# A change to a kernel

A Trainium2 kernel in raw Bass. Each change is traced through the code before it is run; then its result is given, and at the end why.

## The inputs

From the reference program:

~~~python
D_MODEL = 1024
BATCH = 1
SEQ = 256
DEPTH = 2
CTX_LEN = 256
GRID_W = 64
N_MIXERS = 2
N_HEADS = 8
HEAD_DIM = 64
V_DIM = 2 * HEAD_DIM
QK_WIDTH = N_HEADS * 2 * HEAD_DIM
V_WIDTH = N_HEADS * V_DIM
ROPE_THETA = 10000.0
ROPE_PAIRS = HEAD_DIM // 4
N_FOURIER_GROUPS = 4
FOURIER_GROUP = D_MODEL // N_FOURIER_GROUPS
D_FF = 2816
N_MOD = 9
Q_BLOCK = 128
EPS = 1e-6
N_ATTN_LAYERS = (DEPTH + N_MIXERS - 1) // N_MIXERS
N_FOURIER_LAYERS = DEPTH // N_MIXERS
DEPTH_2 = 1
CHUNK = 64
SB_BLOCK = 128
SB_HEADS = 8
SB_HEAD_DIM = 64
SB_WIDTH = SB_HEADS * SB_HEAD_DIM
RET_HEADS = 8
RET_QK_DIM = 64
RET_V_DIM = 128
RET_QK_WIDTH = RET_HEADS * RET_QK_DIM
RET_V_WIDTH = RET_HEADS * RET_V_DIM
IN_COLS = 3 * SB_WIDTH + 2 * RET_QK_WIDTH + 2 * RET_V_WIDTH
N_BRANCHES = 2
ROPE_BASE = 10000.0
N_GROUPS = 4
EXPERTS_PER_GROUP = 4
N_EXPERTS = N_GROUPS * EXPERTS_PER_GROUP
TOP_K_IN_GROUP = 2
D_FF_EXPERT = 512
_drawn_inputs = setup_inputs
def setup_inputs(seed=0):
    out = dict(first_inputs(seed))
    for name, value in second_inputs(seed + 1).items():
        if name != "x":
            out[name + "_2"] = value
    return out
def setup_inputs(seed=0):
    import zlib
    import numpy as np
    out = dict(_drawn_inputs(seed))
    spreads = {}
    factors = {'attn_q_g': 3.68,
     'attn_k_g': 4.026,
     'attn_lam_q1': 3.816,
     'attn_lam_k1': 5.071,
     'attn_lam_q2': 3.929,
     'attn_lam_k2': 8.0,
     'norm_mix_g_2': 2.679,
     'b_gate_2': 6.304,
     'ret_norm_g_2': 5.062,
     'norm_ffn_g_2': 3.184,
     'b_group_router_2': 4.149,
     'b_expert_router_2': 4.061,
     'norm_final_g_2': 2.841}
    for name, (base, spread) in spreads.items():
        noise = np.random.default_rng([zlib.crc32(name.encode()), seed]).standard_normal(out[name].shape)
        drawn = base * np.exp(spread * noise) if base else spread * noise
        out[name] = __import__('jax').numpy.asarray(drawn.astype(out[name].dtype))
    for name, factor in factors.items():
        out[name] = (out[name] * factor).astype(out[name].dtype)
    return out
~~~

## The kernel

This version passes the check below. Parts that the changes do not touch are left out, as marked.

~~~python
from contextlib import ExitStack
import numpy as np
import concourse.bass as bass
from concourse import mybir
F32 = mybir.dt.float32
F32R = mybir.dt.float32r
ALU = mybir.AluOpType
ACT = mybir.ActivationFunctionType
AX_X = mybir.AxisListType.X
P = 128
D = 1024
KD = D // P
SEQ = 256
CTX = 256
BOTH = SEQ + CTX
X_COLS = slice(CTX, BOTH)
D_FF = 2816
N_MOD = 9
EPS = 1e-6
U = 4
HEADS = 8
LAM_INIT = 0.2
THIRDS = (8, 8, 6)
MOD_W = 256
MOD_UNITS = N_MOD * D // MOD_W
MOD_NEED = 2 * D // MOD_W
MOD_FIRST = 3 * D // MOD_W
# ... lines 28 to 34 left out
ROW_BATCH = 4
QUAD_LAG = 6
QUADS = MOD_JOBS // ROW_TILES
GATE_ROWS_AT = {3: 8, 4: 9, 6: 10, 7: 11}
BATCH_COPY_AT = {7: 2, 19: 3, 35: 4, 51: 5, 63: 6}
BATCH_TURN_AT = {10: 2, 22: 3, 38: 4, 54: 5, 66: 6}
# ... lines 41 to 46 stand in the diff
EXP_FF = 512
BIG = 1e30
SLOTS = 5 * P
SLOTS_FIRST = 2 * P
# ... lines 51 to 61 left out
EARLY_HEADS = 6
# ... lines 63 to 101 left out
def make_constants():
    c = np.zeros((P, N_CONST), np.float32)
    def put(name, a):
        at, n = CONST[name]
# ... lines 106 to 116 left out
        for dst in range(P):
# ... lines 118 to 121 left out
    before = (i[:, None] < i[None, :]).astype(np.float32)
# ... lines 123 to 134 left out
    pos = np.where((j < 32)[:, None], (t // 64)[None, :], (t % 64)[None, :]).astype(np.float32)
    ang = (pos * freq16[j % 16][:, None]).astype(np.float32)
    put("cosA", np.cos(ang.astype(np.float64)))
    put("sinA", np.sin(ang.astype(np.float64)))
    freq32 = (np.float32(10000.0) ** (-(np.arange(32, dtype=np.float32)) / 32)).astype(np.float32)
    ang = (t[None, :].astype(np.float32) * freq32[i % 32][:, None]).astype(np.float32)
    put("cosB", np.cos(ang.astype(np.float64)))
    put("sinB", np.sin(ang.astype(np.float64)))
    gamma = 1.0 - 2.0 ** (-5.0 - np.arange(HEADS, dtype=np.float64))
# ... lines 144 to 152 stand in the diff
    rows = np.concatenate([np.arange(SLOTS), np.arange(4), 256 + P * np.arange(4), np.arange(3) , [0]])
# ... lines 154 to 164 stand in the diff
        table[name] = (r, rounds, nk)
        r += rounds
    return table
def stream():
    def ffn(name):
        for t, size in enumerate(THIRDS):
            yield f"{name}.up{t}", 2 * size // U, KD
            yield f"{name}.down{t}", KD // U, size
    yield from ffn("l0f1")
# ... lines 174 to 192 left out
def build(nc, t, out):
    ph = phases()
# ... lines 195 to 198 left out
    with ExitStack() as ctx:
# ... lines 200 to 214 left out
        xs = sb("xs", KD * BOTH)
# ... lines 216 to 224 left out
        modc = sb("modc", 3 * 72)
# ... lines 226 to 233 left out
        sq = sb("sq", 2 * BOTH)
        sqsum = sb("sqsum", BOTH)
        rs = sb("rs", BOTH)
        rv_at = place[0]
        rv_ = sb("rv_", BOTH)
        rstd = sb("rstd", BOTH)
# ... lines 240 to 243 left out
        hhi = sb("hhi", KD * BOTH, F32R)
        hlo = sb("hlo", KD * BOTH, F32R)
# ... lines 246 to 265 left out
        A = At(region)
        QKW = SEQ + BOTH
# ... lines 268 to 285 left out
        oT = sb("oT", HEADS * SEQ, at=A.at)
        A.at += 4 * HEADS * SEQ
# ... lines 288 to 296 stand in the diff
        sbv = A("sbv", 2 * 512)
        rq = A("rq", 4 * SEQ)
        rk = A("rk", 4 * SEQ)
        rvt = A("rvt", 2 * D)
# ... lines 301 to 308 left out
        A = At(region)
# ... lines 310 to 327 left out
        ps = ctx.enter_context(nc.psum_tensor("ps", [P, 8 * 512], F32))
        def bank(b, n=512, first=0, parts=slice(0, P)):
            return ps[parts, 512 * b + first:512 * b + first + n]
# ... lines 331 to 335 left out
        evacuated = sem("evacuated")
# ... lines 337 to 350 left out
        sq_ready = sem("sq_ready")
        sq_used = sem("sq_used")
        sq_summed = sem("sq_summed")
        f_ready = sem("f_ready")
        var_ready = sem("var_ready")
        rstd_ready = sem("rstd_ready")
# ... lines 357 to 409 left out
        def y_done(p):
# ... lines 411 to 421 left out
        def const(name, cols_=None):
            at, n = CONST[name]
            return cst[:, at:at + (n if cols_ is None else cols_)]
# ... lines 425 to 433 left out
        def row_unit(m):
# ... lines 435 to 437 left out
            dst = mod_early[4 + j] if j < 4 else modw[:, (j - 4) * KD * MOD_W:(j - 3) * KD * MOD_W]
            return 1, MOD_UNITS - MOD_LATE + j, dst, slot_landed[j], 32
        def chunk(x, c, width=None, part=slice(0, BOTH)):
            width = width or (NORM_W if x is nhi or x is nlo else BOTH)
            w = (part.stop if part.stop is not None else width) - (part.start or 0)
            return x[:, bass.ds(c * width + (part.start or 0), w)]
# ... lines 444 to 465 left out
        FOURIER_NORM = 4
        LATE_HIDDEN = sum(THIRDS)
# ... lines 468 to 474 stand in the diff
            at = 72 * c + 24 * s
            return modc[:, at:at + KD].unsqueeze(2).to_broadcast([P, KD, SHIFT_COLS])
        S = {}
# ... lines 478 to 481 left out
        for name in ("in_lam", "v_done", "qk_summed", "in_dft", "in_dec0", "in_dec1", "in_router", "router_scaled",
# ... lines 483 to 515 left out
        def _(sp):
# ... lines 517 to 570 left out
            def ffn(name, w_gu, w_d, mods=False):
                at = 0
                for th, size in enumerate(THIRDS):
                    r0, rounds, _ = ph[f"{name}.up{th}"]
                    cuts = MOD_CUTS[th] if mods else (0, rounds)
                    for i0, i1 in zip(cuts, cuts[1:]):
                        if r0 + i0 == 0:
                            continue
                        def up(i):
                            for u in range(U):
                                slab(i + r0, u, KD, cols_of(w_gu, 2 * i + (at + u // 2 + (D_FF // P if u % 2 else 0))))
                                if mods:
                                    mod_load(i + r0, u, r0 + i0)
                        if i1 - i0 > 1:
                            with sp.Fori(i0, i1) as i:
                                up(i)
                        else:
                            up(i0)
                    r0, rounds, _ = ph[f"{name}.down{th}"]
                    for i in range(rounds):
                        for u in range(U):
                            c = U * i + u
                            slab(r0 + i, u, size, k128(w_d[at * P:(at + size) * P, :])[:, :, c * P:(c + 1) * P])
                            if mods:
                                mod_load(r0 + i, u, r0 + i)
                    at += size
# ... lines 597 to 606 left out
            def late_units(js):
                for j in js:
                    if j == 4:
                        sp.wait_ge(mod_jobs, MOD_JOBS)
                    l, m, dst, landed_, _ = row_unit(MOD_FIRST + j)
                    mod_unit(l, m, dst[:, :], landed_)
            sp.wait_ge(slab_done, U * ph["l0f1.down2"][0])
# ... lines 614 to 622 left out
            sp.wait_ge(evacuated, 4 * ph["k"][0])
            sp.wait_ge(mod_first_done, len(BATCH_BANK))
            for i, name in enumerate(("attn_lam_q1", "attn_lam_k1", "attn_lam_q2", "attn_lam_k2")):
                sp.dma_start(lamv[:, 64 * i:64 * i + 64], t[name][0:1, :].to_broadcast([P, 64])).then_inc(S["in_lam"], 16)
            sp.dma_start(half_rows[:, :], t["half_rows"]).then_inc(S["in_lam"], 16)
            plain("v", w, 2 * KD)
            plain("wo", t["attn_w_o"][0], 0)
            ffn("l0f2", t["ffn2_w_gu"][0], t["ffn2_w_d"][0])
            sp.wait_ge(evacuated, 4 * ph["l0f2.up0"][0])
# ... lines 632 to 637 stand in the diff
                plain(name, w, c0)
            def decay_load(h):
                if h >= 2:
# ... lines 641 to 648 left out
            sp.wait_ge(evacuated, 4 * ph["sbq"][0])
# ... lines 650 to 653 left out
            sp.dma_start(rbias[:, 0:4], t["b_group_router_2"][0:1, :].to_broadcast([P, 4])).then_inc(S["in_router"], 16)
            sp.dma_start(rbias[:, 4:20], t["b_expert_router_2"][0:1, :].to_broadcast([P, 16])).then_inc(S["in_router"], 16)
# ... lines 656 to 662 left out
            sp.dma_start(gfin[:, :], t["norm_final_g_2"].rearrange("(a n) -> a n", a=1).to_broadcast([P, D])).then_inc(S["in_router"], 16)
# ... lines 664 to 686 left out
        def _(act):
# ... lines 688 to 733 left out
            def row_copy(batch):
# ... lines 735 to 740 left out
                nc.scalar.activation(row_buffer(batch), bank(BATCH_BANK[batch], MOD_W), ACT.Copy).then_inc(mod_rows_copied, 1)
            def hidden_pair(r, p, T, j, split0, split1):
# ... lines 743 to 745 left out
                act.wait_ge(evacuated, U * r + 2 * p + 2)
                nc.scalar.activation(chunk(hhi, j, part=tok(T)), hf[:, p * BOTH:p * BOTH + T], ACT.Copy).then_inc(hhi_ready, 1)
# ... lines 748 to 753 stand in the diff
            def hidden_pair_late(r, p, h, j, split0, split1):
                act.wait_ge(evacuated, U * r + 2 * p + 2)
                nc.scalar.activation(sg[:, p * BOTH:p * BOTH + SEQ], nt[:, p * BOTH:p * BOTH + SEQ], ACT.Silu, bias=bcol[:, 2 * p:2 * p + 1]).then_inc(sg_ready, 1)
                split0()
                act.wait_ge(f_ready, h + 1)
                nc.scalar.activation(chunk(hhi, j, part=X_COLS), hf[:, p * BOTH:p * BOTH + SEQ], ACT.Copy).then_inc(hhi_ready, 1)
                split1()
            h_at = [0]
            def ffn(name, T, squares=None, mods=False, late=None):
                for th, size in enumerate(THIRDS):
                    key = f"{name}.up{th}"
                    r0, rounds, nk = ph[key]
                    def up(i, last):
                        n_k = next_nk(key) if last else nk
                        for p in range(2):
                            def split(u):
                                split_hi(i + (r0 + 1), u, n_k)
                                if mods:
                                    mod_scale(i + r0, u, r0)
                            if T == SEQ:
                                hidden_pair_late(i + r0, p, 2 * i + (h_at[0] + p), 2 * i + p, lambda: split(2 * p), lambda: split(2 * p + 1))
                                continue
                            hidden_pair(i + r0, p, T, 2 * i + p, lambda: split(2 * p), lambda: split(2 * p + 1))
                            if mods and U * (r0 + i) + 2 * p + 1 in BATCH_COPY_AT:
                                row_copy(BATCH_COPY_AT[U * (r0 + i) + 2 * p + 1])
                    if mods:
                        for i in range(rounds):
                            up(i, i == rounds - 1)
                    else:
                        run(act, rounds, up)
                    if T == SEQ:
                        h_at[0] += size
                    plain(f"{name}.down{th}", squares=squares if th == len(THIRDS) - 1 else None,
                          mods=0 if mods and th < len(THIRDS) - 1 else None, late=late if th == len(THIRDS) - 1 else None,
                          side=(lambda c: row_copy(BATCH_COPY_AT[U * ph[f"{name}.down{th}"][0] + c])
                                if U * ph[f"{name}.down{th}"][0] + c in BATCH_COPY_AT else None) if mods else None)
            def square(s, T, k, after):
                if after:
                    act.wait_ge(evacuated, after)
                if k == 1 and s:
                    act.wait_ge(sq_summed, s)
                if k >= 2:
                    act.wait_ge(sq_used, (KD - 1) * s + k - 1)
                nc.scalar.activation(sq[:, (k % 2) * BOTH:(k % 2) * BOTH + T], chunk(xs, k, part=tok(T)), ACT.Square).then_inc(sq_ready, 1)
# ... lines 798 to 820 stand in the diff
                return s, lambda k: acol[:, 24 * c + 8 * part + k:24 * c + 8 * part + k + 1], (c, part)
            act.dma_start(cst[:, 0:N_CONST_FIRST], t["consts"][:, 0:N_CONST_FIRST]).then_inc(in_const, 16)
            for dst, src in vector_rows():
                act.dma_start(dst, src).then_inc(in_vec, 16)
# ... lines 825 to 839 left out
            def first_hi(k):
                if k == 0:
                    act.wait_ge(first_gain, 1)
                src = x_rstd[k // 4][:, k % 4 * BOTH:(k % 4 + 1) * BOTH]
                for c in range(2):
                    at = CTX * (1 - c)
                    ins = nc.scalar.activation(chunk(nhi, k, part=slice(at, at + SEQ)), src[:, at:at + SEQ], ACT.Identity,
                                               bias=modc[:, 72 * c + k:72 * c + k + 1], scale=acol[:, 24 * c + k:24 * c + k + 1])
# ... lines 848 to 857 left out
            def qk_square(n):
# ... lines 859 to 862 left out
                if n < HEADS:
                    src, dst = qk[:, h * QKW + SEQ:(h + 1) * QKW], sq[:, (h % 2) * BOTH:(h % 2 + 1) * BOTH]
                else:
                    src, dst = qk[:, h * QKW:h * QKW + SEQ], sq[:, (h % 2) * BOTH:(h % 2) * BOTH + SEQ]
# ... lines 867 to 880 left out
            def keep_v(c, half):
# ... lines 882 to 885 left out
                dst = vv[:, 2 * half * D:2 * (half + 1) * D].rearrange("p (t n) -> p t n", t=2)[:, :, c * 2 * P:(c + 1) * 2 * P]
# ... lines 887 to 893 left out
            def exps(n):
# ... lines 895 to 897 left out
                for c in range(2):
                    ti = 2 * (n % 2) + c
                    nc.scalar.activation(ee[:, ti * BOTH:(ti + 1) * BOTH], bank(4 + ti), ACT.Exp, bias=mx[:, ti:ti + 1],
                                         scale=0.125, accum_out=rsum[:, ti:ti + 1]).then_inc(S["exp_done"], 1)
            def turned_copy(n):
# ... lines 903 to 906 left out
                dst = aTs[h % 2][:, :].rearrange("p (k n) -> p k n", k=4)[:, :, q * P:(q + 1) * P]
# ... lines 908 to 914 left out
            def o_hi(h):
                act.wait_ge(S["on_full"], h + 1)
                nc.scalar.activation(chunk(nhi, h, part=slice(0, SEQ)), oT[:, h * SEQ:(h + 1) * SEQ], ACT.Copy).then_inc(S["on_hi"], 1)
            last = 2 * HEADS - 1
# ... lines 919 to 938 left out
                o_hi(h)
            plain("wo", squares=(2, SEQ), late=mod_late(2, 0, 2))
# ... lines 941 to 954 stand in the diff
            norm_root(6, SEQ)
            def rows_hi(k):
                act.wait_ge(nt_ready, scaled_before(6) + k + 1)
                nc.scalar.activation(chunk(nhi, k, part=slice(0, SEQ)), nt[:, (k % 2) * BOTH:(k % 2) * BOTH + SEQ], ACT.Copy).then_inc(nhi_ready, 1)
            plain("sbq", side=rows_hi)
            plain("sbk", side=lambda c: rows_hi(U + c))
            def beside(T):
                for c in range(4):
                    if T == SBO_AT[c]:
                        act.wait_ge(S["sbo_done"], c + 1)
                        nc.scalar.activation(chunk(nhi, c, part=X_COLS), bank(6, SEQ), ACT.Copy).then_inc(S["sb_hi"], 1)
                for c in range(4):
                    if T == Z_AT[c]:
# ... lines 968 to 972 left out
                        nc.scalar.activation(wk(0), wk(1), ACT.Ln, bias=const("ones", 1)).then_inc(S["sp_done"], 1)
# ... lines 974 to 1019 left out
            def gather_hi(k, first):
                act.wait_ge(S["g_ps"], (0 if first else KD) + k + 1)
                src = bank(k, SEQ) if first else bank(4 + k % 4, SLOTS - SLOTS_FIRST)
                at = k * SLOTS + (0 if first else SLOTS_FIRST)
                nc.scalar.activation(xghi[:, at:at + (SLOTS_FIRST if first else SLOTS - SLOTS_FIRST)], src, ACT.Copy,
                                     scale=col("norm_ffn", k)).then_inc(S["g_hi"], 1)
# ... lines 1026 to 1095 left out
        def _(dve):
# ... lines 1097 to 1140 left out
            def late_lo(late, k):
                s, gain, set_ = late
# ... lines 1143 to 1151 left out
            def late_split(name):
                r0, rounds, _ = ph[name]
                split_lo(r0 + rounds, U - 1, next_nk(name))
# ... lines 1155 to 1233 left out
            def ffn(name, T, gate, squares, mods=False, late=None):
                for th, size in enumerate(THIRDS):
                    key = f"{name}.up{th}"
                    r0, rounds, nk = ph[key]
                    def up(i, last):
                        n_k = next_nk(key) if last else nk
                        for p in range(2):
                            def split(u):
                                split_lo(i + (r0 + 1), u, n_k)
                                if mods:
                                    mod_job(i + r0, u)
                            if T == SEQ:
                                hidden_pair_late(i + r0, p, 2 * i + (h_at[0] + p), 2 * i + p, lambda: split(2 * p), lambda: split(2 * p + 1))
                                continue
                            hidden_pair(i + r0, p, T, 2 * i + (h_at[0] + p), 2 * i + p, lambda: split(2 * p), lambda: split(2 * p + 1))
                    if mods:
                        for i in range(rounds):
                            up(i, i == rounds - 1)
                    else:
                        run(dve, rounds, up)
                    h_at[0] += size
                    if mods and th == 0:
                        first_gates()
                    plain(f"{name}.down{th}", add_to_x(T, gate), mods=0 if mods and th < len(THIRDS) - 1 else None,
                          squares=(squares, T) if th == len(THIRDS) - 1 else None, late=late if th == len(THIRDS) - 1 else None,
                          side=layer_columns if mods and th == 1 else None)
# ... lines 1260 to 1272 left out
            def add_to_x(T, gate):
                def evac(u, c):
                    g = gate(c)
                    for i, (col_, at) in enumerate(zip(g, (T - SEQ, 0))):
                        x = chunk(xs, c, part=slice(BOTH - T + at, BOTH - T + at + SEQ))
                        ins = v.scalar_tensor_tensor(out=x, in0=bank(u, SEQ, at), scalar=col_, in1=x, op0=ALU.mult, op1=ALU.add)
                    ins.then_inc(evacuated, 1)
# ... lines 1280 to 1291 stand in the diff
                    for b, at in zip(shift(k), (T - SEQ, 0)):
                        part = slice(BOTH - T + at, BOTH - T + at + SEQ)
                        f = nt[:, (k % 2) * BOTH + at:(k % 2) * BOTH + at + SEQ]
                        ins = v.scalar_tensor_tensor(out=chunk(nlo, k, part=part), in0=f, scalar=b,
# ... lines 1296 to 1314 stand in the diff
                return lambda k: [acol[:, 24 * c + 8 * s + k:24 * c + 8 * s + k + 1] for c in sets]
            def mod_shift(sets, s):
                return lambda k: [modc[:, 72 * c + 24 * s + k:72 * c + 24 * s + k + 1] for c in sets]
# ... lines 1318 to 1321 left out
            def take_mod(sets, l, b0, b1, last=True):
                for i, (k, cond) in enumerate(sets):
                    ins = v.tensor_tensor(modc[:, 72 * k + b0:72 * k + b1], modps[:, 72 * l + b0:72 * l + b1, cond],
# ... lines 1325 to 1348 left out
            for i in range(8):
                dve.wait_ge(x_rows_turned, i + 1)
                half, tc = i % 2, i // 2
                dst = xs[:, :].rearrange("p (k n) -> p k n", k=KD)[:, 4 * half:4 * half + 4, tc * P:(tc + 1) * P]
# ... lines 1353 to 1368 left out
            def first_scale(k):
                src = x_rstd[k // 4][:, k % 4 * BOTH:(k % 4 + 1) * BOTH]
# ... lines 1371 to 1375 left out
            def first_lo(k):
                dve.wait_ge(nhi_ready, k + 1)
                dve.wait_ge(nt_ready, k + 1)
                v.tensor_tensor(chunk(nlo, k, part=slice(0, BOTH)), nt[:, (k % 2) * BOTH:(k % 2 + 1) * BOTH],
                                chunk(nhi, k, part=slice(0, BOTH)).bitcast(F32), ALU.subtract).then_inc(nlo_ready, 1)
# ... lines 1381 to 1393 left out
                gate_cols(XC, 0)
            ffn("l0f1", BOTH, gates_of((0, 1), 0), 1, mods=True)
# ... lines 1396 to 1404 stand in the diff
                return evac
            plain("k", keep(lambda c: qk[:, bass.ds(c * QKW + SEQ, BOTH)], BOTH))
# ... lines 1407 to 1415 left out
            def qk_inverse(i):
                x = slice(0, BOTH) if i == 0 else slice(BOTH, QKW)
                dve.wait_ge(S["qk_summed"], HEADS * (i + 1))
                v.tensor_scalar(tq[0:2 * HEADS, x], bank(5 - i, BOTH if i == 0 else SEQ, parts=slice(0, 2 * HEADS)), 1.0 / 64, EPS, ALU.mult, ALU.add).then_inc(S["qk_var"], 1)
# ... lines 1420 to 1485 left out
            def o_inverse(i):
                x = slice(i * SEQ, (i + 1) * SEQ)
                sums = bank(4, SEQ, SEQ, parts=slice(0, HEADS)) if i else bank(2, SEQ, SEQ, parts=slice(0, HEADS))
# ... lines 1489 to 1499 left out
            last = 2 * HEADS - 1
# ... lines 1501 to 1532 left out
            plain("wo", add_to_x(SEQ, gates_of((0,), 1)), squares=(2, SEQ), late=mod_late(2, 0, 2))
            late_norm(mod_late(2, 0, 2), "wo")
            dve.wait_ge(rstd_ready, 3)
# ... lines 1536 to 1547 stand in the diff
            mix_late = (6, lambda k: col("norm_mix", k), None)
            ffn("l1f2", SEQ, gates_of((2,), 2), 6, late=mix_late)
            late_norm(mix_late, "l1f2.down2")
            dve.wait_ge(rstd_ready, 7)
            def rows_lo(k):
                dve.wait_ge(nhi_ready, splits_before(7) + k + 1)
                v.tensor_tensor(chunk(nlo, k, part=slice(0, SEQ)), nt[:, (k % 2) * BOTH:(k % 2) * BOTH + SEQ],
                                chunk(nhi, k, part=slice(0, SEQ)).bitcast(F32), ALU.subtract).then_inc(nlo_ready, 1)
            def rows_norm(k):
                if k >= 2:
                    dve.wait_ge(nlo_ready, splits_before(7) + k - 1)
                v.scalar_tensor_tensor(out=nt[:, (k % 2) * BOTH:(k % 2) * BOTH + SEQ], in0=chunk(xs, k, part=X_COLS), scalar=col("norm_mix", k),
                                       in1=rstd[:, 0:SEQ], op0=ALU.mult, op1=ALU.mult).then_inc(nt_ready, 1)
                if k:
                    rows_lo(k - 1)
            def scaled_chunks_of(x):
                def evac(u, c):
                    v.tensor_tensor(x[:, c * SEQ:(c + 1) * SEQ], bank(u, SEQ), rstd[:, 0:SEQ], ALU.mult).then_inc(evacuated, 1)
# ... lines 1566 to 1568 left out
            def rows_of(x, width):
                def evac(p, c):
                    dst = x[:, :].rearrange("p (t n) -> p t n", t=2)[:, :, c * 2 * P:(c + 1) * 2 * P]
                    v.tensor_copy(dst, bank(2 * p).rearrange("p (t n) -> p t n", t=2)).then_inc(evacuated, 2)
# ... lines 1573 to 1699 left out
                link(v.scalar_tensor_tensor(out=l3[:, h], in0=bank(6 + h, 20), scalar=tn("rstd", 2)[:, h:h + 1], in1=rbias[:, :], op0=ALU.mult, op1=ALU.add))
# ... lines 1701 to 1713 left out
            link(v.tensor_scalar(tn("late", 3), slot_row("three"), cm, 4.0, ALU.add, ALU.is_ge))
            v.tensor_tensor(order[:, 1:4], tn("late", 3), slot_row("three"), ALU.add).then_inc(S["rt_order"], 1)
# ... lines 1716 to 1757 left out
            v.tensor_copy(w5[:, :, 4:5], tn2("rstd", 1))
# ... lines 1759 to 1821 left out
                v.scalar_tensor_tensor(out=out_t[:, h * D:(h + 1) * D], in0=x_tok[:, h * D:(h + 1) * D], scalar=tn("rstd", 2)[:, h:h + 1],
                                       in1=gfin[:, :], op0=ALU.mult, op1=ALU.mult).then_inc(S["fin_out"], 1)
        @block.tensor
        def _(pe):
# ... lines 1826 to 1950 left out
            def ffn(name, T, norm, mods=False, squares=None):
                n_up, part_up = (N_COLS_LATE, X_SHIFT) if T == SEQ else (T, tok(T))
                for th, size in enumerate(THIRDS):
                    r0, rounds, nk = ph[f"{name}.up{th}"]
                    def up(i, first=False):
                        for u in range(U):
                            start = isinstance(i, int) and r0 + i == 0
                            if first and u < 2:
                                if u == 0:
                                    first_pair(r0, nk, n_up, nhi, nlo, part_up, late(norm) if T == SEQ else normed(norm), start)
                            else:
                                slab(i + r0, u, nk, n_up, nhi, nlo, part_up, start)
                            if mods:
                                row_steps(U * (r0 + i) + u)
                    if mods:
                        for i in range(rounds):
                            up(i, th == i == 0)
                    elif th == 0:
                        up(0, True)
                        rounds_of(1, rounds, up)
                    else:
                        rounds_of(0, rounds, up)
                    r0, rounds, nk = ph[f"{name}.down{th}"]
                    for i in range(rounds):
                        for u in range(U):
                            c = U * i + u
                            if c < 2:
                                if c == 0:
                                    first_pair(r0, nk, T, hhi, hlo, tok(T), lambda k: pe.wait_ge(hlo_ready, h_at[0] + k + 1))
                            else:
                                slab(r0 + i, u, nk, T, hhi, hlo, tok(T))
                            if mods:
                                row_steps(U * (r0 + i) + u)
                    h_at[0] += size
                if squares:
                    norm_sum(*squares)
# ... lines 1987 to 2064 left out
            def qk_head(h):
# ... lines 2066 to 2073 left out
                rows = half_rows[:, h * P:(h + 1) * P]
# ... lines 2075 to 2129 left out
            def o_sum(h):
                pe.wait_ge(S["on_sq"], h + 1)
                first, last = (0, EARLY_HEADS - 1) if h < EARLY_HEADS else (EARLY_HEADS, HEADS - 1)
# ... lines 2133 to 2188 left out
            for k in range(EARLY_HEADS, HEADS):
                wo_pair(0, k)
            for k in range(4, HEADS):
# ... lines 2192 to 2228 stand in the diff
            plain("sbk")
            def pair_scores(o, k_, q_, j, c):
                s = slice(64 * j, 64 * j + 64)
                pe.matmul(bank(o, SEQ), k_[s, c * SEQ:c * SEQ + P], q_[s, c * SEQ:(c + 1) * SEQ], start=True, stop=True)
                return pe.matmul(bank(o, P, SEQ), k_[s, c * SEQ + P:(c + 1) * SEQ], q_[s, c * SEQ + P:(c + 1) * SEQ], start=True, stop=True)
            def beside(T):
                for c in range(4):
                    if T == SBO_AT[c]:
                        pe.wait_ge(S["lk_done"], 2 * c + 2)
                        if c == 0:
                            pe.wait_ge(evacuated, U * ph["rk"][0])
# ... lines 2240 to 2246 left out
                for c in range(4):
                    if T == Z_AT[c]:
                        if c == 0:
                            pe.wait_ge(evacuated, U * ph["rq"][0])
# ... lines 2251 to 2454 left out
_INS = ["x", "c", "ctx", "c_ctx", "norm_g", "w_mod", "b_mod", "ffn1_w_gu", "ffn1_w_d", "ffn2_w_gu", "ffn2_w_d",
        "attn_w_qkv", "attn_w_o", "attn_q_g", "attn_k_g", "attn_lam_q1", "attn_lam_k1", "attn_lam_q2", "attn_lam_k2",
        "attn_sub_g", "fourier_w", "norm_mix_g_2", "w_in_2", "w_gate_2", "b_gate_2", "w_sb_out_2", "w_ret_out_2",
        "ret_norm_g_2", "w_out_2", "norm_ffn_g_2", "w_group_router_2", "b_group_router_2", "w_expert_router_2",
        "b_expert_router_2", "w_exp_gate_2", "w_exp_up_2", "w_exp_down_2", "norm_final_g_2"]
def kernel(**inputs):
    import numpy as _np
    import concourse.bacc as _bacc
    from concourse import mybir as _mybir
    from concourse.bass_utils import run_bass_kernel_spmd as _run
# ... lines 2465 to 2471 stand in the diff
        arrays[f"const_{name}"] = a
        tensors[name] = nc.dram_tensor(f"const_{name}", a.shape, _mybir.dt.float32, kind="ExternalInput").ap()
    out = nc.dram_tensor("out_0", (1, SEQ, D), _mybir.dt.float32, kind="ExternalOutput").ap()
# ... lines 2475 to 2477 left out
~~~

## The check

Each version is built for the chip and then run in the instruction-level simulator with its race detector on. The run must end, and the outputs must be finite and agree with the reference within bounds. A version can fail by a data race, a semaphore race, a deadlock, NaN or inf, wrong values, a read of memory that it has not written, or a refusal by the build. The simulator fills memory that was never written with NaN and refuses most reads of bytes that still belong to an earlier tile. The race detector takes semaphore waits and drains, with what follows from them, as order. Queue order serves between TensorE's matmuls and transposes, except in the row-tile case below; on another engine it does not order a compute instruction's write after an earlier compute instruction's read, whatever the distance. It also counts as data races, when nothing orders them, two engines on one PSUM bank and 32-partition quadrant, reads included; two matmuls from different row tiles of one tiling mode into one bank and quadrant; and two Pool instructions in which different Q7 cores both read or both write the same 16 partitions, the cores being counted from each operand's start partition. A wait on an engine's compute instruction covers its earlier compute instructions. Most reads of SBUF or PSUM bytes last written under another tensor's name are refused, padding included.

## Change 1, to the kernel above

~~~diff
--- before.py
+++ after.py
@@ -41,6 +41,10 @@
 BATCH_BANK = (5, 6, 5, 6, 6, 6, 6, 5, 6)
 FIRST_QUADS = 3
 LATE_ROWS = 7
+FOURIER_GROUPS = 4
+FREQ = tuple(range(1, P)) + (0,)
+SPEC_W = 2 * P + 2
+N_DFT = 2 * SPEC_W + 4 * SPEC_W
 N_EXPERTS = 16
 N_GROUPS = 4
 IN_GROUP = 4
@@ -144,9 +148,14 @@
     s, tt = np.arange(SEQ)[:, None], np.arange(SEQ)[None, :]
     dec = np.where(tt // 64 >= s // 64, 1.0, 0.0)[None] * gamma[:, None, None] ** np.abs(tt - s)[None]
     decay = np.concatenate([dec[:, :P, :], dec[:, P:, P:]], axis=2).transpose(1, 0, 2)
-    a = 2 * np.pi * (np.outer(np.arange(256), np.arange(256)) % 256) / 256
-    dft_d = (np.concatenate([np.cos(a), np.sin(a)], 1) / 16).reshape(2, P, 512).transpose(1, 0, 2)
-    dft_n = (np.stack([np.cos(a), -np.sin(a)], 1) / 16).reshape(2, P, 512).transpose(1, 0, 2)
+    def angles(x, y):
+        return 2 * np.pi * (np.outer(x, y) % 256) / 256
+    n = np.arange(256)
+    a = angles(n, np.array(FREQ))
+    dft_d = np.concatenate([np.cos(a), np.sin(a), np.cos(angles(n, np.array([P]))), np.zeros((256, 1))], 1) / 16
+    a = angles(n, np.arange(SPEC_W))
+    dft_n = np.concatenate([np.cos(a), -np.sin(a)], 1) / 16
+    dft = np.concatenate([x.reshape(2, P, -1).transpose(1, 0, 2).reshape(P, -1) for x in (dft_d, dft_n)], 1)
     sel = np.zeros((HEADS, HEADS, P))
     for e in range(HEADS):
         sel[e, e] = 1.0
@@ -154,11 +163,14 @@
     return {
         "consts": c,
         "decay": np.ascontiguousarray(decay.reshape(P, HEADS * DEC_W), np.float32),
-        "dft": np.ascontiguousarray(np.concatenate([dft_d.reshape(P, 1024), dft_n.reshape(P, 1024)], 1), np.float32),
+        "dft": np.ascontiguousarray(dft, np.float32),
         "half_rows": np.ascontiguousarray(halves.transpose(2, 1, 0).reshape(2 * HEADS, HEADS * P), np.float32),
         "head_rows": np.ascontiguousarray(sel.reshape(HEADS, HEADS * P), np.float32),
         "slot_rows": np.ascontiguousarray(np.tile(rows, (P, 1)), np.float32),
     }
+def fourier_rows():
+    rows = [256 * g + k for g in range(FOURIER_GROUPS) for k in FREQ]
+    return rows + [256 * g + 256 - (k or P) for g in range(FOURIER_GROUPS) for k in FREQ]
 def phases():
     table, r = {}, 0
     for name, rounds, nk in stream():
@@ -288,9 +300,12 @@
         assert A.at <= 229344 - 32
         A = At(region)
         A.at = modw_at
-        dft = A("dft", 2048)
+        dft = A("dft", N_DFT)
         xf = A("xf", KD * SEQ)
-        yt = A("yt", 2 * 4 * 512)
+        yt = A("yt", 2 * FOURIER_GROUPS * SPEC_W)
+        shift16 = A("shift16", 2 * KD)
+        edge_hi = A("edge_hi", SEQ, F32R, parts=FOURIER_GROUPS)
+        edge_lo = A("edge_lo", SEQ, F32R, parts=FOURIER_GROUPS)
         A = At(region)
         sbq = A("sbq", 4 * SEQ)
         sbk = A("sbk", 4 * SEQ)
@@ -468,7 +483,17 @@
         def splits_before(s):
             return KD * (s - (1 if s > FOURIER_NORM else 0))
         def scaled_before(s):
-            return KD * {0: 0, 1: 1, FOURIER_NORM: 2, 6: 3}[s]
+            return KD * {0: 0, 1: 1, 6: 2}[s]
+        SPEC_BANK = ((5, 6), (7, 4), (0, 1), (2, 3))
+        FREQ_BANK = (5, 6, 7, 4)
+        EDGE_BANK = 3
+        def spectrum(g, tc):
+            return yt[:, (2 * g + tc) * SPEC_W:(2 * g + tc + 1) * SPEC_W]
+        def edge_rows(x):
+            return x[P - 1:P, :].rearrange("p (k n) -> p k n", k=KD)[:, FOURIER_GROUPS:, X_COLS]
+        def turned_tokens(g):
+            b = bank(FREQ_BANK[g], SPEC_W)
+            return b[0:P - 1, SEQ:0:-1]
         def shifts(x):
             return x[:, :].rearrange("p (k n) -> p k n", k=KD)[:, :, BOTH:BOTH + SHIFT_COLS]
         def shift_of(c, s):
@@ -632,6 +657,9 @@
             sp.dma_start(dft[:, :], t["dft"]).then_inc(S["in_dft"], 16)
             ffn("l1f1", t["ffn1_w_gu"][1], t["ffn1_w_d"][1])
             plain("fourier", t["fourier_w"][0], 0)
+            sp.wait_ge(S["y_copied"], FOURIER_GROUPS + 2)
+            for dst, src in ((hhi, edge_hi), (hlo, edge_lo)):
+                sp.dma_start(edge_rows(dst).bitcast(F32), src[:, :].bitcast(F32)).then_inc(S["in_dft"], 16)
             ffn("l1f2", t["ffn2_w_gu"][1], t["ffn2_w_d"][1])
             w = t["w_in_2"][0]
             for name, c0 in (("sbq", 0), ("sbk", 4), ("rq", 12), ("sbv", 8), ("rk", 16), ("rv", 20)):
@@ -748,6 +776,9 @@
                 split1()
             def late_hi(late, k):
                 s, gain, set_ = late
+                if s == FOURIER_NORM:
+                    nc.scalar.activation(xf[:, k * SEQ:(k + 1) * SEQ], chunk(xs, k, part=X_COLS), ACT.Copy, scale=gain(k)).then_inc(S["xf_ready"], 1)
+                    return
                 if k == 0 and set_ is not None:
                     nc.scalar.activation(shifts(nhi), shift_of(*set_), ACT.Copy)
                 nc.scalar.activation(chunk(nhi, k, part=X_COLS), chunk(xs, k, part=X_COLS), ACT.Copy, scale=gain(k)).then_inc(nhi_ready, 1)
@@ -798,23 +829,16 @@
             def norm_root(s, T):
                 act.wait_ge(var_ready, 2 * s + 2)
                 nc.scalar.activation(rstd[:, 0:T], rv_[:, 0:T], ACT.Sqrt).then_inc(rstd_ready, 1)
-            def norm_hi(s, T, shift, full=None, between=None):
+            def norm_hi(s, T, shift, between=None):
                 for k in range(KD):
                     if between:
                         between(k)
                     act.wait_ge(nt_ready, scaled_before(s) + k + 1)
                     src = nt[:, (k % 2) * BOTH:(k % 2) * BOTH + T]
-                    if full is not None:
-                        nc.scalar.activation(full[:, k * SEQ:(k + 1) * SEQ], src, ACT.Identity, bias=shift(k)[0]).then_inc(S["xf_ready"], 1)
-                        if s == FOURIER_NORM:
-                            continue
                     halves = list(zip(shift(k), (T - SEQ, 0)))
                     for b, at in halves:
                         ins = nc.scalar.activation(chunk(nhi, k, part=slice(BOTH - T + at, BOTH - T + at + SEQ)), src[:, at:at + SEQ], ACT.Identity, bias=b)
                     ins.then_inc(nhi_ready, 1)
-            def norm(s, T, shift, full=None):
-                norm_root(s, T)
-                norm_hi(s, T, shift, full)
             def mod_shift(sets, s):
                 return lambda k: [modc[:, 72 * c + 24 * s + k:72 * c + 24 * s + k + 1] for c in sets]
             def mod_late(s, c, part):
@@ -941,14 +965,22 @@
             norm_root(2, SEQ)
             ffn("l0f2", SEQ, squares=(3, SEQ), late=mod_late(3, 2, 0))
             norm_root(3, SEQ)
-            ffn("l1f1", SEQ, squares=(4, SEQ))
-            norm(4, SEQ, mod_shift((2,), 1), full=xf)
-            for i in range(8):
-                act.wait_ge(S["y_done"], i + 1)
-                nc.scalar.activation(yt[:, 512 * i:512 * i + 512], bank(i % 4), ACT.Copy).then_inc(S["y_copied"], 1)
-            for c in range(KD):
-                act.wait_ge(S["f_done"], c + 1)
-                nc.scalar.activation(chunk(hhi, c, part=X_COLS), bank(4 + c % 4, SEQ), ACT.Copy).then_inc(S["f_hi"], 1)
+            ffn("l1f1", SEQ, squares=(4, SEQ), late=mod_late(FOURIER_NORM, 2, 1))
+            norm_root(FOURIER_NORM, 2)
+            act.wait_ge(rstd_ready, FOURIER_NORM + 1)
+            for g in range(FOURIER_GROUPS):
+                act.wait_ge(S["y_done"], 2 * g + 1)
+                nc.scalar.activation(spectrum(g, 0), bank(SPEC_BANK[g][0], SPEC_W), ACT.Copy, scale=rstd[:, 0:1]).then_inc(S["y_copied"], 1)
+            def freq_hi(g, n):
+                act.wait_ge(S["f_done"], n)
+                nc.scalar.activation(chunk(hhi, g, part=X_COLS), bank(FREQ_BANK[g], SEQ), ACT.Copy).then_inc(S["f_hi"], 1)
+                nc.scalar.activation(chunk(hhi, FOURIER_GROUPS + g, part=X_COLS)[0:P - 1], turned_tokens(g), ACT.Copy).then_inc(S["f_hi"], 1)
+            freq_hi(0, 1)
+            freq_hi(1, 2)
+            act.wait_ge(S["f_done"], 3)
+            nc.scalar.activation(edge_hi[:, :], bank(EDGE_BANK, SEQ, 0, slice(0, FOURIER_GROUPS)), ACT.Copy).then_inc(S["y_copied"], 1)
+            freq_hi(2, 4)
+            freq_hi(3, 5)
             plain("fourier", squares=(5, SEQ), late=mod_late(5, 2, 2))
             norm_root(5, SEQ)
             ffn("l1f2", SEQ, squares=(6, SEQ), late=(6, lambda k: col("norm_mix", k), None))
@@ -1280,12 +1312,12 @@
                 return evac
             def gates_of(sets, s):
                 return lambda c: [gcol[:, bass.ds(24 * k + 8 * s + c, 1)] for k in sets]
-            def norm_var(s, T):
+            def norm_var(s, T, sums=None):
                 dve.wait_ge(sq_summed, s + 1)
-                v.tensor_scalar(rs[:, 0:T], bank(4, T), 1.0 / D, EPS, ALU.mult, ALU.add).then_inc(var_ready, 1)
+                v.tensor_scalar(rs[:, 0:T], bank(4, T) if sums is None else sums, 1.0 / D, EPS, ALU.mult, ALU.add).then_inc(var_ready, 1)
                 dve.wait_ge(var_ready, 2 * s + 1)
                 v.reciprocal(rv_[:, 0:T], rs[:, 0:T]).then_inc(var_ready, 1)
-            def norm_apply(s, T, gain, shift, split=True):
+            def norm_apply(s, T, gain, shift):
                 dve.wait_ge(rstd_ready, s + 1)
                 def lo_of(k):
                     dve.wait_ge(nhi_ready, splits_before(s) + k + 1)
@@ -1296,19 +1328,16 @@
                                                      in1=chunk(nhi, k, part=part).bitcast(F32), op0=ALU.add, op1=ALU.subtract)
                     ins.then_inc(nlo_ready, 1)
                 for k in range(KD):
-                    if k >= 2 and split:
+                    if k >= 2:
                         dve.wait_ge(nlo_ready, splits_before(s) + k - 1)
-                    elif k >= 2:
-                        dve.wait_ge(S["xf_ready"], k - 1)
                     for a, at in zip(gain(k), (T - SEQ, 0)):
                         ins = v.scalar_tensor_tensor(out=nt[:, (k % 2) * BOTH + at:(k % 2) * BOTH + at + SEQ],
                                                      in0=chunk(xs, k, part=slice(BOTH - T + at, BOTH - T + at + SEQ)), scalar=a,
                                                      in1=rstd[:, at:at + SEQ], op0=ALU.mult, op1=ALU.mult)
                     ins.then_inc(nt_ready, 1)
-                    if k and split:
+                    if k:
                         lo_of(k - 1)
-                if split:
-                    lo_of(KD - 1)
+                lo_of(KD - 1)
             def mod_late(s, c, part):
                 return s, lambda k: acol[:, 24 * c + 8 * part + k:24 * c + 8 * part + k + 1], (c, part)
             def mod_gain(sets, s):
@@ -1396,9 +1425,6 @@
             norm_var(1, BOTH)
             norm_apply(1, BOTH, mod_gain((0, 1), 1), mod_shift((0, 1), 1))
             late_split("l0f1.down2")
-            def norm(s, T, gain, shift, split=True):
-                norm_var(s, T)
-                norm_apply(s, T, gain, shift, split)
             def keep(dst_of, width):
                 def evac(u, c):
                     v.tensor_copy(dst_of(c), bank(u, width)).then_inc(evacuated, 1)
@@ -1536,12 +1562,27 @@
             ffn("l0f2", SEQ, gates_of((0,), 2), 3, late=mod_late(3, 2, 0))
             late_norm(mod_late(3, 2, 0), "l0f2.down2")
             dve.wait_ge(rstd_ready, 4)
+            v.tensor_scalar(shift16[:, :].rearrange("p (k n) -> p k n", k=KD), modc[:, 168:168 + KD].unsqueeze(2).to_broadcast([P, KD, 2]), 16.0, None, ALU.mult)
             ffn("l1f1", SEQ, gates_of((2,), 0), 4)
-            norm(4, SEQ, mod_gain((2,), 1), mod_shift((2,), 1), split=False)
-            late_split("l1f1.down2")
-            for c in range(KD):
-                dve.wait_ge(S["f_hi"], c + 1)
-                v.tensor_tensor(chunk(hlo, c, part=X_COLS), bank(4 + c % 4, SEQ), chunk(hhi, c, part=X_COLS).bitcast(F32), ALU.subtract).then_inc(S["f_lo"], 1)
+            norm_var(FOURIER_NORM, 2, bank(4, 2, 510))
+            dve.wait_ge(rstd_ready, FOURIER_NORM + 1)
+            for g in range(FOURIER_GROUPS):
+                dve.wait_ge(S["y_done"], 2 * g + 2)
+                v.tensor_scalar(spectrum(g, 1), bank(SPEC_BANK[g][1], SPEC_W), rstd[:, 1:2], None, ALU.mult).then_inc(S["f_lo"], 1)
+                if g == 1:
+                    late_split("l1f1.down2")
+            def freq_lo(g):
+                dve.wait_ge(S["f_hi"], 2 * g + 1)
+                v.tensor_tensor(chunk(hlo, g, part=X_COLS), bank(FREQ_BANK[g], SEQ), chunk(hhi, g, part=X_COLS).bitcast(F32), ALU.subtract).then_inc(S["f_lo"], 1)
+                dve.wait_ge(S["f_hi"], 2 * g + 2)
+                k = FOURIER_GROUPS + g
+                v.tensor_tensor(chunk(hlo, k, part=X_COLS)[0:P - 1], turned_tokens(g), chunk(hhi, k, part=X_COLS)[0:P - 1].bitcast(F32), ALU.subtract).then_inc(S["f_lo"], 1)
+            freq_lo(0)
+            freq_lo(1)
+            dve.wait_ge(S["y_copied"], FOURIER_GROUPS + 1)
+            v.tensor_tensor(edge_lo[:, :], bank(EDGE_BANK, SEQ, 0, slice(0, FOURIER_GROUPS)), edge_hi[:, :].bitcast(F32), ALU.subtract).then_inc(S["y_copied"], 1)
+            freq_lo(2)
+            freq_lo(3)
             plain("fourier", add_to_x(SEQ, gates_of((2,), 1)), squares=(5, SEQ), late=mod_late(5, 2, 2))
             late_norm(mod_late(5, 2, 2), "fourier")
             dve.wait_ge(rstd_ready, 6)
@@ -2192,37 +2233,64 @@
                 wo_pair(2, k)
             plain("wo", first=1, part=slice(0, SEQ))
             ffn("l0f2", SEQ, 2)
-            ffn("l1f1", SEQ, 3, squares=(4, SEQ))
-            pe.wait_ge(S["in_dft"], 16)
-            pe.wait_ge(evacuated, U * ph["fourier"][0])
-            for g in range(4):
+            ffn("l1f1", SEQ, 3)
+            def over_width(g):
                 pe.wait_ge(S["xf_ready"], 2 * g + 2)
                 for tc in range(2):
-                    i = 2 * g + tc
-                    if i >= 4:
-                        pe.wait_ge(S["y_copied"], i - 3)
                     for k in range(2):
                         at = (2 * g + k) * SEQ + tc * P
-                        ins = pe.matmul(bank(i % 4), xf[:, at:at + P], dft[:, 512 * k:512 * k + 512], start=(k == 0), stop=(k == 1))
+                        ins = pe.matmul(bank(SPEC_BANK[g][tc], SPEC_W), xf[:, at:at + P], dft[:, SPEC_W * k:SPEC_W * (k + 1)], start=(k == 0), stop=(k == 1))
                     ins.then_inc(S["y_done"], 1)
-            def over_tokens(c):
-                if c >= 4:
-                    pe.wait_ge(S["f_lo"], c - 3)
-                pe.wait_ge(S["y_copied"], 2 * (c // 2) + 2)
-                for j in range(4):
-                    tc, sine = j // 2, j % 2
-                    at = (2 * (c // 2) + tc) * 512 + SEQ * sine + (c % 2) * P
-                    ins = pe.matmul(bank(4 + c % 4, SEQ), yt[:, at:at + P], dft[:, 1024 + 512 * tc + SEQ * sine:1024 + 512 * tc + SEQ * (sine + 1)],
-                                    start=(j == 0), stop=(j == 3))
+            def token_sums():
+                pe.wait_ge(sq_ready, KD * (FOURIER_NORM + 1))
+                pe.wait_ge(sq_used, (KD - 1) * (FOURIER_NORM + 1))
+                for tc in range(2):
+                    o, last = bank(4, 1, 510 + tc), (KD - 1) % 2 * BOTH + tc * P
+                    pe.matmul(o, sqsum[:, tc * P:(tc + 1) * P], const("ones", 1), start=True, stop=False)
+                    ins = pe.matmul(o, sq[:, last:last + P], const("ones", 1), start=False, stop=True)
+                ins.then_inc(sq_summed, 1)
+            def token_waves(tc, sine, n):
+                at = 2 * SPEC_W + (2 * tc + sine) * SPEC_W
+                return dft[:, at:at + n]
+            def over_tokens(g):
+                pe.wait_ge(S["y_copied"], g + 1)
+                pe.wait_ge(S["f_lo"], g + 1)
+                o = bank(FREQ_BANK[g], SPEC_W)
+                for tc in range(2):
+                    for sine in range(2):
+                        pe.matmul(o, spectrum(g, tc)[:, sine * P:(sine + 1) * P], token_waves(tc, sine, SPEC_W), start=(tc == sine == 0), stop=False)
+                for k in range(2):
+                    c = 2 * g + k
+                    ins = pe.matmul(o[:, 0:SEQ + 1:SEQ], dft[:, SPEC_W * k:SPEC_W * k + P], shift16[:, 2 * c:2 * c + 2], start=False, stop=(k == 1))
                 ins.then_inc(S["f_done"], 1)
-            for c in range(4):
-                over_tokens(c)
+            def edges():
+                pe.wait_ge(S["y_copied"], FOURIER_GROUPS)
+                pe.wait_ge(S["f_lo"], FOURIER_GROUPS)
+                o = bank(EDGE_BANK, SEQ, 0, slice(0, FOURIER_GROUPS))
+                for tc in range(2):
+                    pe.matmul(o, yt[:, tc * SPEC_W + 2 * P::2 * SPEC_W], token_waves(tc, 0, SEQ), start=(tc == 0), stop=False)
+                for k in range(2):
+                    at = SPEC_W * k + 2 * P
+                    ins = pe.matmul(o[:, 0:1], shift16[:, 2 * k::4], dft[:, at:at + 1], start=False, stop=(k == 1))
+                ins.then_inc(S["f_done"], 1)
+            pe.wait_ge(S["in_dft"], 16)
+            pe.wait_ge(evacuated, U * ph["fourier"][0] - 2)
+            over_width(0)
+            over_width(1)
+            token_sums()
+            over_width(2)
+            pe.wait_ge(evacuated, U * ph["fourier"][0])
+            over_width(3)
+            over_tokens(0)
+            over_tokens(1)
+            edges()
+            over_tokens(2)
+            over_tokens(3)
             def f_chunk(k):
-                if k == 0:
-                    pe.wait_ge(S["y_copied"], KD)
-                if k + 4 < KD:
-                    over_tokens(k + 4)
-                pe.wait_ge(S["f_lo"], k + 1)
+                if k == FOURIER_GROUPS:
+                    pe.wait_ge(S["in_dft"], 48)
+                g = k % FOURIER_GROUPS
+                pe.wait_ge(S["f_lo"], FOURIER_GROUPS + 2 * g + 1 + k // FOURIER_GROUPS)
             plain("fourier", xh=hhi, xl=hlo, chunk_ready=f_chunk)
             ffn("l1f2", SEQ, 5)
             plain("sbq", chunk_ready=late(6))
@@ -2465,7 +2533,7 @@
     nc = _bacc.Bacc("TRN2", target_bir_lowering=False, num_devices=1)
     arrays, tensors = {}, {}
     for name in _INS:
-        a = _np.ascontiguousarray(inputs[name])
+        a = _np.ascontiguousarray(inputs[name][:, fourier_rows()] if name == "fourier_w" else inputs[name])
         arrays[f"in_{name}"] = a
         tensors[name] = nc.dram_tensor(f"in_{name}", a.shape, _mybir.dt.from_np(a.dtype), kind="ExternalInput").ap()
     for name, a in make_constants().items():
~~~

### Trace

1. Hunks in order.
- Constants: `FREQ`, `SPEC_W` = 258, `N_DFT` = 1548.
- Host `dft`: two 258-wide width blocks, two 516-wide token blocks; `fourier_rows()` permutes `fourier_w`.
- SBUF: `dft`, `yt` (2064 columns), new `shift16`, `edge_hi`, `edge_lo` (F32R, 4 partitions).
- `scaled_before(6)` drops to 16; `SPEC_BANK`, `FREQ_BANK`, `EDGE_BANK` = 3; `edge_rows`, `turned_tokens`.
- SP: waits `y_copied` >= 6, two DMAs into partition 127 of `hhi`, `hlo`, on `in_dft`.
- ACT: `late_hi` writes `xf` for norm 4; `norm` removed; `spectrum(g, 0)`, `freq_hi`, `edge_hi`.
- DVE: `norm_var` takes `sums`; `split` removed; `shift16`, `spectrum(g, 1)`, `freq_lo`, `edge_lo`.
- PE: `over_width`, `token_sums`, `over_tokens`, `edges`, new `f_chunk`.

2. Counts. `N_DFT`: 2·258 + 2·516 = 1548, matching the host array. `nt_ready` lost norm 4's eight increments with `norm_apply(4)`, so 16 before norm 6 agrees. `fourier_rows` has 1024 entries: 256g + {1..127, 0}, then 256g + {255..129, 128}, a permutation. `xf_ready` gets eight increments, now from `late_hi`. The body of ACT's `plain` is left out.

3. Semaphores by hand.
- `y_copied`: ACT gives 1..4 (spectra) and 5 (`edge_hi`). DVE gives 6 after `dve.wait_ge(S["y_copied"], FOURIER_GROUPS + 1)`. One sequence.
- `f_lo`: DVE only, 1..4 from spectra, 5..12 from `freq_lo`. `f_chunk` waits k=0: 5, k=3: 11, k=4: 6, k=7: 12, each the increment of chunk k.
- `f_done`: tokens 0, tokens 1, edges, tokens 2, tokens 3 give 1..5. ACT waits 1, 2, 3, 4, 5 in that order.
- `in_dft`: 16 from `dft`, then 32 more. Can the wait at 16 be met by an edge DMA? Those issue after `y_copied` 6, which follows PE's own `wait_ge(S["in_dft"], 16)`. The wait at 48 needs all three.

4. Deadlock through SP? SP stalls at `y_copied` >= 6 after issuing the fourier slabs. `y_copied` 6 needs `f_done` 3 and `f_hi` 4, none needing a later slab. DVE's `late_split` at g == 1 needs a slab already issued. `token_sums` needs `sq_ready` 40 and `sq_used` 35, produced during down2. No printed cycle; the slot waits in `slab` are left out.

5. Bank reuse on PE.
- `over_width(2)` writes bank 4 (g=1 uses banks 7, 4; g=2 uses 0, 1). Correction: `over_width(1)` writes bank 4 columns 0:258, then `token_sums` writes columns 510, 511. `start=True` clears bits only, and g=1's group is complete. For tc=1 the clear follows tc=0's finished group.
- DVE reads bank 4 in `norm_var` after `sq_summed` 5, and `spectrum(1, 1)` later; PE writes bank 4 again in `over_tokens(3)` after `f_lo` >= 4.
- `over_width(2)` on banks 0, 1 follows `evacuated` >= U·r − 2: the last round evacuates `bank(u)` for u = 0..3, so u = 0, 1 are done. `over_width(3)` on banks 2, 3 waits the full count.
- `over_tokens(0)`, bank 5: `y_copied` 1. `over_tokens(1)`, bank 6: `f_lo` 2 covers DVE's read at 1. `over_tokens(2)`, bank 7: read by ACT at `y_copied` 2. `edges`, bank 3: DVE's `spectrum(3, 1)` is `f_lo` 4, waited.
- The fourier slabs' first write follows `f_lo` >= 5, after all spectra. Bank 3 is reached after k=7's wait of 12, past `edge_lo`.

6. ACT against DVE on `FREQ_BANK[g]`. `freq_hi(g, n)` issues two activations, both reading that bank:
- first `bank(FREQ_BANK[g], SEQ)`, `.then_inc(S["f_hi"], 1)`, value 2g+1;
- second `turned_tokens(g)`, partitions 0:127 of the same bank, value 2g+2.

`freq_lo(g)` begins with `dve.wait_ge(S["f_hi"], 2 * g + 1)` and then reads `bank(FREQ_BANK[g], SEQ)` on all 128 partitions. For g=0: ACT reads bank 5 (`f_hi` 1), DVE is released and reads bank 5, while ACT's second activation reads bank 5 columns 256 down to 1.

Does anything order the pair? ACT's second read waits on nothing from DVE. DVE waits for `f_hi` 2 only after its first subtraction has been issued. DVE's earlier waits (`rstd_ready` 5, `y_done`, the split in `late_split`) concern ACT work before `freq_hi(0, 1)` or PE work. The Trainium skill, "PSUM — Partial Sum Buffer", states that a ScalarE read and a VectorE read on one bank and quadrant collide, even on disjoint columns, and the check counts such a pair. All four quadrants overlap here. The pattern repeats for g=1 (bank 6, wait 3 against increment 4), g=2 (bank 7) and g=3 (bank 4). The removed code had one ACT read per `f_hi` step, so its wait covered the bank. This pair is unordered on every schedule.

7. `shift16`. DVE writes it with no increment. PE reads it in `over_tokens(0)` after `f_lo` >= 1, an increment of a later DVE instruction, which covers it. It lies in the area from `modw_at`. SP loads `dft` there after `evacuated` reaches l0f2.up0, and the write comes later than that. Its source `modc[:, 168:176]` is 72·2 + 24, the old `mod_shift((2,), 1)`. Ordered as far as printed.

8. `rstd`, `rs`, `rv_`. ACT waits `rstd_ready` 5 before using `scale=rstd[:, 0:1]`, and DVE does the same for `rstd[:, 1:2]`. `norm_var` reads two columns, both written on 128 partitions by `token_sums`. Overwriting `rstd` against l1f1's earlier reads follows `var_ready` 10 from DVE, which covers DVE's reads.

9. Edge DMAs. The destination is partition 127, chunks 4..7, which `[0:P - 1]` leaves unwritten. The source is `edge_hi` and `edge_lo` after `y_copied` 6. Earlier PE reads of `hhi` in down2 precede `f_done` 3, which precedes that count. Both sides are `.bitcast(F32)`, so no cast is asked of SP. PE reads after `in_dft` 48.

10. Operands. `SPEC_W` 258 fits one bank. `o[:, 0:SEQ + 1:SEQ]` is columns 0 and 256, whose bits the group's first matmul set. `yt[:, 256::516]` gives 4 columns (256, 772, 1288, 1804); tc=1 gives 514..2062, also 4. `shift16[:, 2k::4]` gives 4. Each DVE op has one PSUM input. On a reversed PSUM read or a one-column matmul output the Trainium skill does not say; no printed line forces a refusal.

11. Values. Output frequency 256 − k at token t equals frequency k at token 256 − t, which `SEQ:0:-1` reads. The shift lands only at token 0 and 256 with factor 16. Frequency 128 comes from `edges`. Consistent.

12. Weighing. The counts, bank reuse and values close. A refusal over the new strided operands is possible but unsupported by the printed lines. The unordered ACT and DVE reads of bank 5 in step 6 stand on every schedule and are met at `freq_lo(0)`. The forecast is a data race by PSUM bank conflict.

Verdict before the run: it fails with a data race (chance of passing: 5 in 100).

### Result

The version failed with a data race.

~~~text
PsumBankConflict: PSUM bank conflict (core 0): DVE READ(ps) and the earlier Activation READ(ps) both use PSUM bank 5, partitions 0-31, and nothing orders them: the earlier instruction is Activation instruction #870 and engine DVE is only synchronized with Activation instructions through #869.
Prior Instruction I-3961 : ACT Activation out=[dt.float32r@hhi_75_set+2304:[[4096, 127], [1, 256]]] in=[dt.float32@ps_set+2816:[[4096, 127], [-1, 256]], 0, 1, 0] func=ActivationFunctionType.Copy  update:S[f_hi]++1
Current Instruction I-8047 : DVE TensorTensor wait:S[f_hi]>=1 out=[dt.float32r@hlo_76_set+256:[[4096, 128], [1, 256]]] in=[dt.float32@ps_set+2560:[[4096, 128], [1, 256]], dt.float32@hhi_75_set+256:[[4096, 128], [1, 256]]] op=AluOpType.subtract  update:S[f_lo]++1
Prior Instruction Traceback:
  File 
~~~

## Trying a fix

Step 6 found this fault. The message shows `freq_lo(0)`: DVE I-8047 waits only `f_hi` >= 1, while Activation #870, I-3961, the `turned_tokens(0)` read, makes the second increment. The same wait serves banks 5, 6, 7 and 4. It must count both reads: `2 * g + 2`.

~~~diff
--- before.py
+++ after.py
@@ -1573,7 +1573,6 @@
                     late_split("l1f1.down2")
             def freq_lo(g):
-                dve.wait_ge(S["f_hi"], 2 * g + 1)
+                dve.wait_ge(S["f_hi"], 2 * g + 2)
                 v.tensor_tensor(chunk(hlo, g, part=X_COLS), bank(FREQ_BANK[g], SEQ), chunk(hhi, g, part=X_COLS).bitcast(F32), ALU.subtract).then_inc(S["f_lo"], 1)
-                dve.wait_ge(S["f_hi"], 2 * g + 2)
                 k = FOURIER_GROUPS + g
                 v.tensor_tensor(chunk(hlo, k, part=X_COLS)[0:P - 1], turned_tokens(g), chunk(hhi, k, part=X_COLS)[0:P - 1].bitcast(F32), ALU.subtract).then_inc(S["f_lo"], 1)
~~~

Both ACT reads of `FREQ_BANK[g]` now end before either DVE read, and ACT next turns to another bank. ACT reaches `f_hi` 2g+2 without any increment from `freq_lo`, so no cycle arises, and the `f_lo` count stays at 12. The remaining risk is a fault hidden behind the first: the edge DMAs into partition 127, their F32R bitcasts, the reused region or the new values. The printed waits close these, so passing is likely. Chance of passing: 80 in 100.

The patched version passed the check.

The run confirms that the wait at `2 * g + 2` ends the conflict, and it reported no fault behind it; the patched version was not run on a chip. The patch cures the fault. DVE's first subtraction gives up running beside ACT's reversed read, an overlap that the bank does not allow. An ACT wait on `f_lo` between its two reads would be another place to mend. "The printed waits close these" is false of the F32R bitcasts and the values: waits only order accesses. For the reused region it rested on left-out lines: the placement of `modw_at` and the waits after the region's earlier uses are not all printed.

## Why change 1 failed

Two engines must not be on one PSUM bank and 32-partition quadrant without order between them, reads included. The check counts such a pair, and the Trainium skill, "PSUM — Partial Sum Buffer", states the rule for the chip. In the original kernel each `f_hi` step had one ACT read, so the wait for `c + 1` covered the bank.

A chip could be harmed too: by that page, reads that overlap in time end with status 1004 and mostly wrong data (not run).

The trace in hindsight. Step 6 decided it, naming the bank and the pair that the message reports. One statement is false: step 5's "`over_width(2)` writes bank 4"; it writes banks 0 and 1, and the step corrected this in place. The counts 1548, 2064, 40, 35 and the `f_chunk` waits 5, 11, 6, 12 recount correctly.

Steps 2, 4 and 5 (reuse of bank 3 by the fourier slabs) rested on left-out `plain` and `slab` bodies. The result settles step 10's doubt for the build: it accepted the reversed PSUM read and the one-column matmul output. The conflicts on banks 6, 7 and 4 were not reported, and step 11's values were not compared in the failing run; the patched version keeps those reads and that arithmetic, and it passed. The trace named no second fault.

To carry over. When a change adds an access, even a read, to a PSUM bank and 32-partition quadrant that another engine also uses, check each pair of accesses by the two engines: one must be ordered after the other, in either direction. A wait that counts only the first of two ScalarE reads does not by itself order the second against the VectorE read that it releases, and here nothing else did.
